# A change to a kernel

A Trainium2 kernel in Tile for eight cores. Each change is traced through the code before it is run; then its result is given, and at the end why.

## The inputs

From the reference program:

~~~python
D_MODEL = 1024
BATCH = 1
SEQ = 1024
DEPTH = 1
EXPAND = 2
D_INNER = EXPAND * D_MODEL
D_CONV = D_INNER // 2
D_RET = D_INNER - D_CONV
RET_HEADS = 4
RET_QK_DIM = 256
RET_V_DIM = D_RET // RET_HEADS
CONV_WIDTH = 31
CHUNK = 128
ROPE_BASE = 10000.0
NORM_EPS = 1e-6
N_IN = 3 * D_CONV + 2 * RET_HEADS * RET_QK_DIM + 2 * D_RET
kernel_name = "hybrid_conformer_conv_retention_adaln"
_first_inputs = setup_float32
_narrow_inputs = setup_float32
_drawn_inputs = setup_float32
def setup_float32(seed: int = 0) -> dict:
    key = jax.random.key(0)
    ks = jax.random.split(key, 16)
    f32 = jnp.float32
    nrm = lambda k, shape, s: jax.random.normal(k, shape, f32) * s
    return {
        "x": nrm(ks[0], (BATCH, SEQ, D_MODEL), 1.0),
        "c": nrm(ks[1], (BATCH, D_MODEL), 1.0),
        "ada_w": nrm(ks[2], (DEPTH, D_MODEL, 3 * D_MODEL), 0.5 * D_MODEL ** -0.5),
        "ada_b": nrm(ks[3], (DEPTH, 3 * D_MODEL), 0.02),
        "norm_g": 1.0 + nrm(ks[4], (DEPTH, D_MODEL), 0.02),
        "w_in": nrm(ks[5], (DEPTH, D_MODEL, N_IN), D_MODEL ** -0.5),
        "conv_w": nrm(ks[6], (DEPTH, CONV_WIDTH, D_CONV), CONV_WIDTH ** -0.5),
        "conv_b": nrm(ks[7], (DEPTH, D_CONV), 0.02),
        "conv_ln_g": 1.0 + nrm(ks[8], (DEPTH, D_CONV), 0.02),
        "conv_ln_b": nrm(ks[9], (DEPTH, D_CONV), 0.02),
        "conv_pw": nrm(ks[10], (DEPTH, D_CONV, D_CONV), D_CONV ** -0.5),
        "ret_gn_g": 1.0 + nrm(ks[11], (DEPTH, D_RET), 0.02),
        "ret_gn_b": nrm(ks[12], (DEPTH, D_RET), 0.02),
        "w_out": nrm(ks[13], (DEPTH, D_INNER, D_MODEL), D_INNER ** -0.5),
        "final_g": 1.0 + nrm(ks[14], (D_MODEL,), 0.02),
    }
def setup_float32(seed=0):
    import zlib
    import numpy as np
    out = dict(_first_inputs(seed))
    spreads = {}
    factors = {'ada_b': 3.791,
     'norm_g': 8.0,
     'conv_b': 27.429,
     'conv_ln_g': 41.248,
     'conv_ln_b': 39.522,
     'ret_gn_g': 27.845,
     'ret_gn_b': 27.975,
     'final_g': 8.34}
    for name, (base, spread) in spreads.items():
        noise = np.random.default_rng([zlib.crc32(name.encode()), seed]).standard_normal(out[name].shape)
        drawn = base * np.exp(spread * noise) if base else spread * noise
        out[name] = __import__('jax').numpy.asarray(drawn.astype(out[name].dtype))
    for name, factor in factors.items():
        out[name] = (out[name] * factor).astype(out[name].dtype)
    return out
def setup_float32(seed=0):
    out = dict(_narrow_inputs(seed))
    wider = {'conv_ln_g': 4.64, 'conv_ln_b': 4.65, 'ret_gn_g': 4.6, 'ret_gn_b': 4.6, 'final_g': 3.26}
    for name, times in wider.items():
        mean = out[name].mean()
        out[name] = (mean + times * (out[name] - mean)).astype(out[name].dtype)
    return out
def setup_float32(seed=0):
    import zlib
    import numpy as np
    out = dict(_drawn_inputs(seed))
    spreads = {}
    factors = {}
    for name, (base, spread) in spreads.items():
        noise = np.random.default_rng([zlib.crc32(name.encode()), seed]).standard_normal(out[name].shape)
        drawn = base * np.exp(spread * noise) if base else spread * noise
        out[name] = __import__('jax').numpy.asarray(drawn.astype(out[name].dtype))
    for name, factor in factors.items():
        out[name] = (out[name] * factor).astype(out[name].dtype)
    return out
def setup_inputs():
    return {k: jnp.asarray(v).astype(jnp.bfloat16) for k, v in setup_float32(0).items()}
~~~

## The kernel

This version passes the check below.

~~~python
import numpy as np
import ml_dtypes
import concourse.bass as bass
from concourse import mybir
from concourse.libnrt import (
    PhysicalAddress,
    get_dma_mask_from_physical,
    logical_to_physical_core_id,
)
F32 = mybir.dt.float32
BF = mybir.dt.bfloat16
ACT = mybir.ActivationFunctionType
ALU = mybir.AluOpType
POOL = mybir.EngineType.Pool
ALL = ("core_a", "core_b", "hbm")
GRP = ("core_b", "hbm")
EPS = 1e-6
NC = 448
def input_shard_spec():
    return {
        "ada_w": (None, None, ALL),
        "ada_b": (None, ALL),
        "x": (None, "core_a", None),
        "conv_w": (None, None, GRP),
        "conv_b": (None, GRP),
        "ret_gn_g": (None, GRP),
        "ret_gn_b": (None, GRP),
    }
def _tables():
    freq = 1.0 / (10000.0 ** np.linspace(0.0, 1.0, 128))
    out = np.zeros((8, 128, 4, 512), np.float64)
    coef = np.zeros((8, 128, 3), np.float32)
    for r in range(8):
        half, h = r // 4, r % 4
        g = 1.0 - 2.0 ** (-5.0 - h)
        loc = np.arange(512, dtype=np.float64)
        pos = loc + 512 * half
        th = freq[:, None] * pos[None, :]
        qd = g ** loc
        kd = g ** (-loc) / 16.0
        out[r, :, 0] = np.cos(th) * qd
        out[r, :, 1] = np.sin(th) * qd
        out[r, :, 2] = np.cos(th) * kd
        out[r, :, 3] = np.sin(th) * kd
        coef[r, :, 0] = half
        coef[r, :, 2] = 1 - half
        coef[r, :, 1] = half * g ** 512.0
    return out.astype(ml_dtypes.bfloat16), coef
def _consts():
    p = np.arange(128)
    c = np.zeros((128, NC), np.float32)
    c[:, 0:128] = np.eye(128)
    k = p[:, None] % 32
    c[:, 128:172] = (np.arange(44)[None, :] == p[:, None] // 32 + 34 - k) & (k < 31)
    c[:, 172:188] = 0.5 * (p[:, None] % 16 == np.arange(16)[None, :])
    c[:, 192:320] = p[:, None] <= p[None, :]
    c[:, 320:448] = k == p[None, :] % 32
    return c.astype(ml_dtypes.bfloat16)
class _Peers:
    def __init__(self, arm):
        self.rank = arm.logical % 8
        self.base = arm.logical - self.rank
        self.node = arm.node_id_4
        self.me = arm.pa.phys
    def phys(self, rank):
        return logical_to_physical_core_id(self.base + rank, self.node, trn_type="TRN2")
    def mask(self, rank):
        return get_dma_mask_from_physical(self.me, self.phys(rank))
    def dst(self, ap, rank, sem):
        pa = PhysicalAddress.from_phys(self.phys(rank))
        return bass.Dst(ap, rid=pa.rid, pnc=pa.pnc, write_sem=sem)
def _bits(mask, take, skip=0):
    on = [e for e in range(16) if mask >> e & 1][skip : skip + take]
    assert len(on) == take
    return sum(1 << e for e in on)
def kernel(tc, ins, outs):
    nc = tc.nc
    out = outs[0]
    tab_np, coef_np = _tables()
    tab_d = nc.inline_tensor(tab_np, name="rot_tables")
    coef_d = nc.inline_tensor(coef_np, name="core_coef")
    const_d = nc.inline_tensor(_consts(), name="consts")
    pe, act, dve, pool, sp = nc.tensor, nc.scalar, nc.vector, nc.gpsimd, nc.sync
    x, w_in = ins["x"], ins["w_in"]
    with (
        tc.sbuf_pool(name="sb", bufs=1) as sb,
        tc.psum_pool(name="pb", bufs=1) as pb,
    ):
        _n = [0]
        def T(shape, dt=BF, name=None, tag=None, bufs=1):
            _n[0] += 1
            nm = name or f"t{_n[0]}"
            return sb.tile(shape, dt, name=nm, tag=tag or nm, bufs=bufs)
        def PS(shape, dt=F32, tag="mm", bufs=5):
            _n[0] += 1
            return pb.tile(shape, dt, tag=tag, bufs=bufs, name=f"p{_n[0]}")
        def PSS(shape, dt=F32):
            return PS(shape, dt, tag="sm", bufs=2)
        modc = T([128, 8, 3], BF, "modc")
        A2 = T([128, 2, 8, 68], BF, "A2")
        ycin = T([128, 2, 8, 64], BF, "ycin")
        gcin = T([128, 4, 256], BF, "gcin")
        yrin = T([128, 4, 256], BF, "yrin")
        s_in = T([128, 512], BF, "s_in")
        out_b = [T([128, 2, 1024], BF, f"out_b{i}") for i in range(4)]
        with (
            tc.collective(
                replica_groups=[list(range(8))],
                shared_outs=[
                    modc[:], A2[:], ycin[:], gcin[:], yrin[:], s_in[:],
                    *[t[:] for t in out_b],
                ],
                sems=12,
            ) as cc,
            tc.manual_schedule(),
        ):
            sem_mod, sem_a, sem_yc, sem_gc, sem_yr, sem_st = cc.sems[:6]
            sem_out = cc.sems[6:]
            def group_send(dst_of, src_of, sem):
                for arm in tc.SwitchCoreId([POOL], n=256):
                    me = _Peers(arm)
                    first = me.rank // 4 * 4
                    cc.remote_dma_fused([
                        bass.RemoteDMATransfer(
                            dma_engine_mask=0xF << (4 * d),
                            srcs=[src_of(d)],
                            dsts=[me.dst(dst_of(me.rank % 4), first + d, sem.sem)],
                            alu_op=bass.HOSTGEN_ALU_COPY,
                        )
                        for d in range(4)
                    ])
            def pair_send(dst, src, sem):
                for arm in tc.SwitchCoreId([POOL], n=256):
                    me = _Peers(arm)
                    to = me.rank ^ 4
                    cc.remote_dma_fused([
                        bass.RemoteDMATransfer(
                            dma_engine_mask=_bits(me.mask(to), 8),
                            srcs=[src],
                            dsts=[me.dst(dst, to, sem.sem)],
                            alu_op=bass.HOSTGEN_ALU_COPY,
                        )
                    ])
            def after(ins, *others):
                for o in others:
                    tc.add_manual_dep(
                        ins.ins, o.ins.name,
                        mybir.DependencyInfo(mybir.DependencyClass.Sync, mybir.DependencyReason.DATA),
                        reason="paces the loads",
                    )
                return ins
            ada = T([128, 8, 384], tag="ada")
            adav = ins["ada_w"][0].rearrange("(p k) n -> p k n", k=8)
            craw = T([128, 8])
            cst = T([128, NC])
            adab = T([1, 384])
            xt = T([128, 4, 1024])
            sp.dma_start(out=ada[:, 0:4], in_=adav[:, 0:4])
            act.dma_start(out=craw[:], in_=ins["c"][0].rearrange("(p k) -> p k", k=8))
            for i in range(2):
                sp.dma_start(out=xt[:, i], in_=x[0, 128 * i : 128 * i + 128, :])
            sp.dma_start(out=ada[:, 4:8], in_=adav[:, 4:8])
            act.dma_start(out=adab[:], in_=ins["ada_b"][:, :])
            sp.dma_start(out=cst[:, 0:192], in_=const_d[:, 0:192])
            for i in range(2, 4):
                sp.dma_start(out=xt[:, i], in_=x[0, 128 * i : 128 * i + 128, :])
            ident, shifts, emask = cst[:, 0:128], cst[:, 128:172], cst[:, 172:188]
            causal = cst[:, 192:320]
            cw = T([128, 16, 4, 16])
            cw0 = T([31, 16, 16])
            pool.dma_start(out=cw0[:], in_=ins["conv_w"][0].rearrange("k (g c) -> k g c", c=16))
            vec = T([28, 128])
            pool.dma_start(out=vec[0:8], in_=ins["norm_g"][0].rearrange("(k p) -> k p", p=128))
            for n, nm in enumerate(("conv_ln_g", "conv_ln_b")):
                pool.dma_start(
                    out=vec[8 + 8 * n : 16 + 8 * n].rearrange("g (h c) -> g h c", h=8),
                    in_=ins[nm][0].rearrange("(h g c) -> g h c", h=8, c=16),
                )
            cbv = T([16, 16])
            pool.dma_start(out=cbv[:], in_=ins["conv_b"][0].rearrange("(g c) -> g c", c=16))
            for n, nm in enumerate(("ret_gn_g", "ret_gn_b")):
                pool.dma_start(
                    out=vec[24 + 2 * n : 26 + 2 * n],
                    in_=ins[nm][0].rearrange("(d p) -> d p", p=128),
                )
            pid = sp.partition_id()
            half = sp.snap(pid // 4)
            h = sp.snap(pid % 4)
            secs = {}
            queue = []
            def bulk(out, in_, *gates, depth=2):
                ins = sp.dma_start(out=out, in_=in_)
                after(ins, *gates, *queue[-depth:][: 1 if len(queue) >= depth else 0])
                queue.append(ins)
                return ins
            def load_w(nm, s, *gates, split=False):
                t = T([128, 8, 256], BF, "w_" + nm, tag="wsec", bufs=7)
                src = w_in[0, :, bass.ds(h * 256 + 1024 * s, 256)].rearrange("(k p) n -> p k n", p=128)
                if split:
                    after(sp.dma_start(out=t[:, 0:4], in_=src[:, 0:4]), *gates)
                    bulk(t[:, 4:8], src[:, 4:8], *gates)
                else:
                    bulk(t[:], src, *gates)
                secs[nm] = t
            zt = T([128, 512])
            dve.memset(zt[:], 0.0)
            onecol = T([1, 1])
            dve.memset(onecol[:], 1.0)
            ones = T([128, 128])
            dve.memset(ones[:], 1.0)
            one_row = ones[0:1, :]
            dve.memset(cw[:], 0.0)
            wrev = T([128, 16, 40])
            epsc = T([128, 1], F32)
            pool.memset(epsc[:], EPS)
            mhalf = T([128, 2], F32)
            pool.memset(mhalf[:], -0.5)
            warm = PS([128, 512], tag="warm", bufs=1)
            def keep_warm(n):
                for _ in range(n):
                    pe.matmul(warm[:], zt[:, 0:128], zt[:], start=True, stop=True)
            keep_warm(9)
            ss = T([128, 4, 2], F32)
            rs = T([128, 4], F32)
            junk_a = T([128, 1024])
            junk_v = T([128, 512])
            ps_x = [[PS([128, 4, 256], BF) for _ in range(2)] for _ in range(2)]
            uT = T([128, 8, 512])
            pbs = []
            def evac(eng, hf, k):
                src, dst = ps_x[hf][k // 4][:, k % 4], uT[:, k, 256 * hf : 256 * hf + 256]
                sck, shk = shs[:, k : k + 1], shs[:, 8 + k : 9 + k]
                if eng is act:
                    act.activation(dst, src, ACT.Identity, scale=sck, bias=shk)
                else:
                    dve.tensor_scalar(
                        out=dst, in0=src, scalar1=sck, scalar2=shk, op0=ALU.mult, op1=ALU.add
                    )
            def part_b(hf, ks, n):
                for i, k in enumerate(ks):
                    for ct in range(2):
                        pe.matmul(
                            pbs[ct][:, 256 * hf : 256 * hf + 256],
                            secs["b"][:, k, 128 * ct : 128 * ct + 128],
                            uT[:, k, 256 * hf : 256 * hf + 256],
                            start=n + i == 0, stop=n + i == 7,
                        )
            def stat_x(i, n=704):
                act.activation(
                    junk_a[:, 0:n], xt[:, i, 0:n], ACT.Square, scale=1.0 / 32, accum_out=ss[:, i, 0:1]
                )
                dve.scalar_tensor_tensor(
                    out=junk_v[:, 0 : 1024 - n], in0=xt[:, i, n:1024], scalar=1.0 / 1024,
                    in1=xt[:, i, n:1024], op0=ALU.mult, op1=ALU.mult, accum_out=ss[:, i, 1:2],
                )
            def add_x(i):
                dve.scalar_tensor_tensor(
                    out=rs[:, i : i + 1], in0=ss[:, i, 0:1], scalar=EPS, in1=ss[:, i, 1:2],
                    op0=ALU.add, op1=ALU.add,
                )
            def pow_x(i):
                r = rs[:, i : i + 1]
                pool.tensor_tensor(out=r, in0=r, in1=mhalf[:, 0:1], op=ALU.pow)
            def root_x(i):
                r = rs[:, i : i + 1]
                act.activation(r, r, ACT.Abs_reciprocal_sqrt)
            def scale_x(i, parts=1, between=None):
                n = 8 // parts
                for p in range(parts):
                    part = xt[:, i, 128 * n * p : 128 * n * (p + 1)]
                    dve.tensor_scalar(
                        out=part, in0=part, scalar1=rs[:, i : i + 1], scalar2=None, op0=ALU.mult
                    )
                    for k in range(n * p, n * p + n):
                        pe.transpose(
                            ps_x[i // 2][k // 4][:, k % 4, 128 * (i % 2) : 128 * (i % 2) + 128],
                            xt[:, i, 128 * k : 128 * k + 128],
                            ident,
                        )
                    if between and p == 0:
                        between()
            cact = T([128, 8])
            act.activation(cact[:], craw[:], ACT.Silu)
            ps_m = PSS([128, 3])
            for j in range(3):
                pe.matmul(
                    ps_m[:, j : j + 1], adab[:, 128 * j : 128 * j + 128], onecol[:],
                    start=j == 0, stop=False,
                )
            for k in range(8):
                for j in range(3):
                    row_mm = pe.matmul(
                        ps_m[:, j : j + 1], ada[:, k, 128 * j : 128 * j + 128], cact[:, k : k + 1],
                        start=False, stop=k == 7 and j == 2,
                    )
            stat_x(0)
            add_x(0)
            pow_x(0)
            stat_x(1)
            root = T([128, 1], F32)
            act.activation(root[:], epsc[:], ACT.Abs_reciprocal_sqrt)
            add_x(1)
            pow_x(1)
            scale_x(0)
            def move_taps(i):
                dst = cw[32 * i : 32 * i + 31, :, i]
                if i < 2:
                    dve.tensor_copy(out=dst, in_=cw0[:])
                else:
                    pool.tensor_copy(out=dst, in_=cw0[:])
            for i in range(2):
                move_taps(i)
            mycol = T([128, 3])
            dve.tensor_copy(out=mycol[:], in_=ps_m[:])
            for arm in tc.SwitchCoreId([POOL], n=256):
                me = _Peers(arm)
                free, masks = 0xFFFF, {}
                for d in sorted(range(8), key=lambda d: d // 4 == me.rank // 4):
                    masks[d] = _bits(me.mask(d) & free, 2)
                    free &= ~masks[d]
                cc.remote_dma_fused([
                    bass.RemoteDMATransfer(
                        dma_engine_mask=masks[d],
                        srcs=[mycol[:]],
                        dsts=[me.dst(modc[:, me.rank], d, sem_mod.sem)],
                        alu_op=bass.HOSTGEN_ALU_COPY,
                    )
                    for d in range(8)
                ])
            W = T([128, 16, 5, 128])
            Wf = W[:].rearrange("p g j n -> p (g j n)").rearrange("p (i c) -> p i c", c=16)
            wrf = wrev[:].rearrange("p g i -> p (g i)")
            def build_w(eng, lo, hi):
                eng.tensor_tensor(
                    out=Wf[:, lo:hi],
                    in0=wrf[:, lo:hi].unsqueeze(2).to_broadcast([128, hi - lo, 16]),
                    in1=emask.unsqueeze(1).to_broadcast([128, hi - lo, 16]),
                    op=ALU.mult,
                )
            def rsqrt(dst, src, scale, n=1):
                dve.tensor_scalar(
                    out=dst, in0=src, scalar1=scale, scalar2=EPS, op0=ALU.mult, op1=ALU.add
                )
                pool.tensor_tensor(out=dst, in0=dst, in1=mhalf[:, 0:n], op=ALU.pow)
            load_w("b", 1, row_mm, split=True)
            load_w("a", 0)
            load_w("k", 4)
            load_w("v", 5)
            def taps():
                for g in range(16):
                    for i in range(2):
                        pe.matmul(
                            ps_w[g // 12][64 * i : 64 * i + 64, 40 * (g % 12) : 40 * (g % 12) + 40],
                            cw[:, g].rearrange("k s c -> k (s c)"),
                            shifts[:, 4 - 4 * i : 44 - 4 * i], start=True, stop=True,
                        )
            for i in range(2, 4):
                move_taps(i)
            ps_w = [PSS([128, 480]), PSS([128, 208])]
            scale_x(1)
            keep_warm(1)
            taps()
            vt = T([128, 44], F32)
            ps_v = ps_w[1][:, 160:204]
            pe.matmul(ps_v[:, 0:28], vec[:], ident[0:28, 0:28], start=True, stop=True)
            cb4 = T([16, 8, 16])
            pool.tensor_copy(out=cb4[:], in_=cbv[:].unsqueeze(1).to_broadcast([16, 8, 16]))
            pe.matmul(
                ps_v[:, 28:44], cb4[:].rearrange("g s c -> g (s c)"), ident[0:16, 0:16],
                start=True, stop=True,
            )
            ng, lng, lnb = vt[:, 0:8], vt[:, 8:16], vt[:, 16:24]
            gg, gb, cb = vt[:, 24:26], vt[:, 26:28], vt[:, 28:44]
            keep_warm(1)
            stat_x(2, 576)
            add_x(2)
            root_x(2)
            stat_x(3, 512)
            scale_x(2)
            act.activation(vt[:], ps_v, ACT.Copy)
            add_x(3)
            root_x(3)
            cc.wait_inc(sem_mod, 16, acquire=[modc[:]])
            mcol = modc[:].rearrange("p r j -> p (r j)")
            shs = T([128, 16], F32)
            dve.scalar_tensor_tensor(
                out=shs[:, 0:8], in0=mcol[:, 8:16], scalar=1.0, in1=ng, op0=ALU.add, op1=ALU.mult
            )
            dve.tensor_copy(out=shs[:, 8:16], in_=mcol[:, 0:8])
            for k in range(4):
                evac(act, 0, k)
            pbs += [PS([128, 512]), PS([128, 512], tag="warm", bufs=1)]
            scale_x(3, 2)
            for k in (4, 5, 6, 7):
                evac(dve, 0, k)
            part_b(0, (0, 4, 1, 5, 2, 6, 7, 3), 0)
            gate_row = tc.dram_tile([1, 1024], BF, name="gate_row")
            gate_b = T([128, 1024])
            act.dma_start(
                out=gate_row[:].rearrange("a (c p) -> p a c", p=128), in_=mcol[:, 16:24].unsqueeze(1)
            )
            act.activation(wrev[:, 0:12].rearrange("p g i -> p (g i)"), ps_w[0][:], ACT.Copy)
            act.activation(wrev[:, 12:16].rearrange("p g i -> p (g i)"), ps_w[1][:, 0:160], ACT.Copy)
            for k in (0, 1, 2):
                evac(act, 1, k)
            for k in (4, 5, 6, 7, 3):
                evac(dve, 1, k)
            act.activation(root[:], epsc[:], ACT.Silu)
            part_b(1, (4, 0, 5, 1, 6, 2, 7, 3), 0)
            pb0, pb1 = pbs
            sp.dma_start(out=gate_b[:], in_=gate_row[0].partition_broadcast(128))
            load_w("q", 3)
            tab = T([128, 4, 512])
            bulk(tab[:], tab_d[bass.ds(pid, 1)].rearrange("a p s t -> (a p) s t"))
            coef = T([128, 3], F32)
            sp.dma_start(out=coef[:], in_=coef_d[bass.ds(pid, 1)].rearrange("a p c -> (a p) c"))
            sp.dma_start(out=cst[:, 192:NC], in_=const_d[:, 192:NC])
            load_w("cg", 2)
            load_w("rg", 6)
            wo = T([128, 16, 1024])
            def load_wo(q, *gates, depth=2):
                bulk(
                    wo[:, 2 * q : 2 * q + 2],
                    ins["w_out"][0, 256 * q : 256 * q + 256, :].rearrange("(k p) n -> p k n", p=128),
                    *gates,
                    depth=depth,
                )
            for q in range(4):
                load_wo(q)
            pw = T([128, 8, 1024])
            for hh in range(8):
                bulk(
                    pw[16 * hh : 16 * hh + 16],
                    ins["conv_pw"][0, 128 * hh : 128 * hh + 128, :].rearrange(
                        "(g c) n -> c g n", c=16
                    ),
                    depth=4 if hh > 1 else 2,
                )
            def proj_part(ps, nm, ct, lo, hi, order=range(8)):
                for n in range(lo, hi):
                    k = order[n]
                    pe.matmul(
                        ps[:], secs[nm][:, k, 128 * ct : 128 * ct + 128], uT[:, k],
                        start=n == 0, stop=n == 7,
                    )
            def proj(nm, ct, order=range(8)):
                ps = PS([128, 512])
                proj_part(ps, nm, ct, 0, 8, order)
                return ps
            ag = T([128, 8, 2, 64])
            th = T([128, 512])
            def glu(ct, pb_, pa_):
                act.activation(th[:], pb_[:], ACT.Tanh, scale=0.5)
                dve.scalar_tensor_tensor(
                    out=ag[:, :, ct],
                    in0=th[:].rearrange("p (t s) -> p s t", s=8),
                    scalar=1.0,
                    in1=pa_[:].rearrange("p (t s) -> p s t", s=8),
                    op0=ALU.add, op1=ALU.mult,
                )
            def shuffle(ct, sem, halo=None):
                for arm in tc.SwitchCoreId([POOL], n=256):
                    me = _Peers(arm)
                    to, free, moves = me.rank ^ 4, 0xFFFF, []
                    for s in range(8) if halo else ():
                        mask = _bits(me.mask(to), 1, s)
                        free &= ~mask
                        moves.append(
                            bass.RemoteDMATransfer(
                                dma_engine_mask=mask,
                                pieces=[
                                    (
                                        [hal_out[16 * q : 16 * q + 16, s, c]],
                                        [
                                            me.dst(
                                                A2[16 * s : 16 * s + 16, c, q, 0:4], to, sem_a.sem
                                            )
                                        ],
                                    )
                                    for q in range(8)
                                    for c in range(2)
                                ],
                                alu_op=bass.HOSTGEN_ALU_COPY,
                            )
                        )
                    each = 1 if halo else 2
                    for s in range(8):
                        moves.append(
                            bass.RemoteDMATransfer(
                                dma_engine_mask=_bits(free, each, each * s),
                                pieces=[
                                    (
                                        [ag[16 * q : 16 * q + 16, s, ct]],
                                        [
                                            me.dst(
                                                A2[16 * s : 16 * s + 16, ct, q, 4:68],
                                                me.rank, sem.sem,
                                            )
                                        ],
                                    )
                                    for q in range(8)
                                ],
                                alu_op=bass.HOSTGEN_ALU_COPY,
                            )
                        )
                    cc.remote_dma_fused(moves)
            def build(eng, lo, hi, step):
                for i in range(lo, hi, step):
                    build_w(eng, i, min(hi, i + step))
            build(pool, 0, 216, 72)
            pa0 = proj("a", 0)
            glu(0, pb0, pa0)
            shuffle(0, sem_a)
            build(dve, 400, 520, 120)
            build(pool, 216, 360, 72)
            pa1 = proj("a", 1)
            glu(1, pb1, pa1)
            hal_out = T([128, 8, 2, 4])
            dve.tensor_scalar(
                out=hal_out[:], in0=ag[:, :, :, 60:64], scalar1=coef[:, 2:3], scalar2=None,
                op0=ALU.mult,
            )
            shuffle(1, sem_a, True)
            build(dve, 520, 640, 120)
            build(pool, 360, 400, 40)
            A2f = A2[:].rearrange("p c q t -> p (c q) t")
            def scale_wo(eng, kt):
                eng.tensor_tensor(out=wo[:, kt], in0=wo[:, kt], in1=gate_b[:], op=ALU.mult)
            def rotary(pss, cs, sn, between=None):
                raw = T([128, 2, 512], tag="raw")
                for d in range(2):
                    act.activation(raw[:, d], pss[d][:], ACT.Copy)
                t1, t2, o = T([128, 2, 512], tag="t1"), T([128, 2, 512], tag="t2"), T([128, 2, 512])
                for d in range(2):
                    dve.tensor_tensor(out=t1[:, d], in0=raw[:, d], in1=tab[:, cs], op=ALU.mult)
                    dve.tensor_tensor(out=t2[:, d], in0=raw[:, d], in1=tab[:, sn], op=ALU.mult)
                    if d == 0 and between:
                        between()
                dve.tensor_tensor(out=o[:, 0], in0=t1[:, 0], in1=t2[:, 1], op=ALU.subtract)
                dve.tensor_tensor(out=o[:, 1], in0=t1[:, 1], in1=t2[:, 0], op=ALU.add)
                return o
            kr = rotary([proj("k", 0), proj("k", 1)], 2, 3)
            v16 = T([128, 4, 256])
            for ii in range(2):
                ps = PS([128, 2, 256])
                for i in range(2):
                    for k in range(8):
                        t0 = 128 * (2 * ii + i)
                        pe.matmul(
                            ps[:, i], uT[:, k, t0 : t0 + 128], secs["v"][:, k],
                            start=k == 0, stop=k == 7,
                        )
                act.activation(v16[:, 2 * ii : 2 * ii + 2], ps[:], ACT.Copy)
            for kt in range(3):
                scale_wo(pool, kt)
            ps_k = PS([128, 4, 256], BF)
            for j in range(4):
                for d in range(2):
                    pe.transpose(
                        ps_k[:, j, 128 * d : 128 * d + 128], kr[:, d, 128 * j : 128 * j + 128], ident
                    )
            kn = T([128, 4, 256])
            act.activation(kn[:], ps_k[:], ACT.Copy)
            y16 = T([128, 16, 64])
            def conv(ct):
                ps = PS([128, 8, 64])
                for q in range(8):
                    g = 8 * ct + q
                    for j in range(5):
                        pe.matmul(
                            ps[:, q], W[:, g, 4 - j], A2f[:, g, j : j + 64],
                            start=j == 0, stop=j == 4,
                        )
                return dve.tensor_tensor(
                    out=y16[:, 8 * ct : 8 * ct + 8],
                    in0=ps[:],
                    in1=cb[:, 8 * ct : 8 * ct + 8].unsqueeze(2).to_broadcast([128, 8, 64]),
                    op=ALU.add,
                )
            cc.wait_inc(sem_a, 32, acquire=[A2[:]])
            conv(0)
            conv(1)
            for arm in tc.SwitchCoreId([POOL], n=256):
                me = _Peers(arm)
                first, r = me.rank // 4 * 4, me.rank % 4
                cc.remote_dma_fused([
                    bass.RemoteDMATransfer(
                        dma_engine_mask=0xF << (4 * d),
                        pieces=[
                            (
                                [y16[16 * (d + 4 * u) : 16 * (d + 4 * u) + 16, 8 * ct : 8 * ct + 8]],
                                [
                                    me.dst(
                                        ycin[32 * r + 16 * ct : 32 * r + 16 * ct + 16, u],
                                        first + d, sem_yc.sem,
                                    )
                                ],
                            )
                            for u in range(2)
                            for ct in range(2)
                        ],
                        alu_op=bass.HOSTGEN_ALU_COPY,
                    )
                    for d in range(4)
                ])
            ps_S = [PS([128, 2, 256]) for _ in range(2)]
            for jj in range(2):
                for d in range(2):
                    for j in range(2):
                        pe.matmul(
                            ps_S[jj][:, d], kn[:, 2 * jj + j, 128 * d : 128 * d + 128],
                            v16[:, 2 * jj + j], start=j == 0, stop=j == 1,
                        )
            sa, s16 = T([128, 512]), T([128, 512])
            act.activation(sa[:], ps_S[0][:].rearrange("p d v -> p (d v)"), ACT.Copy)
            dve.tensor_tensor(
                out=s16[:], in0=ps_S[1][:].rearrange("p d v -> p (d v)"), in1=sa[:], op=ALU.add
            )
            pair_send(s_in[:], s16[:], sem_st)
            for kt in range(3, 6):
                scale_wo(dve, kt)
            mark = T([1, 1])
            sent = pool.memset(mark[:], 0.0)
            for kt in (6, 7):
                scale_wo(pool, kt)
            for q in range(4, 8):
                load_wo(q, sent, depth=8)
            xr = T([128, 4, 256])
            mine = x[0].rearrange("(b t u q) (i n) -> q i u b t n", b=2, u=2, q=4, i=4)[bass.ds(h, 1)]
            for i in range(4):
                ld = sp.dma_start(
                    out=xr[32 * i : 32 * i + 32].rearrange("t (u b) n -> t u b n", u=2),
                    in_=mine[:, i].rearrange("q u b t n -> (q t) u b n"),
                )
                after(ld, queue[-1])
            fg4 = T([128, 256])
            for i in range(4):
                sp.dma_start(
                    out=fg4[32 * i : 32 * i + 32],
                    in_=ins["final_g"][256 * i : 256 * i + 256].partition_broadcast(32),
                )
            lnt = T([128, 3, 8, 128], tag="ada")
            dd, d2, z = lnt[:, 0], lnt[:, 1], lnt[:, 2]
            def order_y():
                cc.wait_inc(sem_yc, 16, acquire=[ycin[:]])
                dve.tensor_copy(
                    out=dd.rearrange("p g (u t) -> p g u t", u=2),
                    in_=ycin[:].rearrange("p u g t -> p g u t"),
                )
            qr = rotary([proj("q", 0), proj("q", 1)], 0, 1, order_y)
            def gate(sg, ct, ps):
                act.activation(
                    sg[:, :, ct, :].rearrange("p q (u t) -> p q u t", u=2),
                    ps[:].rearrange("p (t u q) -> p q u t", u=2, q=4), ACT.Silu,
                )
            sgc, sgr = T([128, 4, 2, 128]), T([128, 4, 2, 128])
            act.activation(d2, dd, ACT.Square)
            gate(sgr, 0, proj("rg", 0))
            ps_ln = PSS([128, 2])
            for n, src in enumerate((dd, d2)):
                for g in range(8):
                    pe.matmul(
                        ps_ln[:, n : n + 1], src[:, g], ones[:, 0:1], start=g == 0, stop=g == 7
                    )
            lnm, lne, rstd = T([128, 1], F32), T([128, 1], F32), T([128, 1], F32)
            dve.tensor_scalar(
                out=lnm[:], in0=ps_ln[:, 0:1], scalar1=1.0 / 1024, scalar2=None, op0=ALU.mult
            )
            dve.tensor_scalar(
                out=lne[:], in0=ps_ln[:, 1:2], scalar1=1.0 / 1024, scalar2=EPS,
                op0=ALU.mult, op1=ALU.add,
            )
            dve.scalar_tensor_tensor(
                out=lne[:], in0=lnm[:], scalar=lnm[:], in1=lne[:], op0=ALU.mult, op1=ALU.subtract
            )
            dve.tensor_scalar(
                out=rstd[:], in0=lne[:], scalar1=-1.0, scalar2=EPS, op0=ALU.mult, op1=ALU.max
            )
            pool.tensor_tensor(out=rstd[:], in0=rstd[:], in1=mhalf[:, 0:1], op=ALU.pow)
            for kt in (8, 9):
                scale_wo(pool, kt)
            ps_rg1 = PS([128, 512])
            proj_part(ps_rg1, "rg", 1, 0, 3)
            P = []
            for jb in range(4):
                lo, hi = 128 * jb, 256 * (jb // 2) + 256
                n = hi - lo
                ps = PS([128, n])
                for d in range(2):
                    pe.matmul(
                        ps[:], kr[:, d, lo : lo + 128], qr[:, d, lo:hi], start=d == 0, stop=d == 1
                    )
                p = T([128, n])
                dve.tensor_tensor(out=p[:, 0:128], in0=ps[:, 0:128], in1=causal, op=ALU.mult)
                if n > 128:
                    act.activation(p[:, 128:n], ps[:, 128:n], ACT.Copy)
                P.append(p)
            proj_part(ps_rg1, "rg", 1, 3, 7)
            dgs, rows_ln = T([128, 2, 128]), T([128, 2, 128])
            dve.tensor_scalar(out=dgs[:, 0], in0=ident, scalar1=rstd[:], scalar2=None, op0=ALU.mult)
            dve.tensor_scalar(
                out=dgs[:, 1], in0=ident, scalar1=rstd[:], scalar2=lnm[:], op0=ALU.mult, op1=ALU.mult
            )
            ps_r = PSS([128, 256])
            pe.matmul(ps_r[:], ones[:], dgs[:].rearrange("p n t -> p (n t)"), start=True, stop=True)
            act.activation(rows_ln[:].rearrange("p n t -> p (n t)"), ps_r[:], ACT.Copy)
            proj_part(ps_rg1, "rg", 1, 7, 8)
            rb, mr = (rows_ln[:, n].unsqueeze(1).to_broadcast([128, 8, 128]) for n in range(2))
            cc.wait_inc(sem_st, 8, acquire=[s_in[:]])
            s_use = T([128, 2, 2, 256])
            dve.tensor_scalar(
                out=s_use[:, 0].rearrange("p d v -> p (d v)"), in0=s_in[:], scalar1=coef[:, 1:2],
                scalar2=None, op0=ALU.mult,
            )
            dve.tensor_tensor(
                out=s_use[:, 1].rearrange("p d v -> p (d v)"),
                in0=s_use[:, 0].rearrange("p d v -> p (d v)"), in1=sa[:], op=ALU.add,
            )
            dve.tensor_tensor(out=dd, in0=dd, in1=rb, op=ALU.mult)
            dve.tensor_tensor(out=dd, in0=dd, in1=mr, op=ALU.subtract)
            gate(sgr, 1, ps_rg1)
            def silu_z(lo, hi):
                for g in range(lo, hi):
                    act.activation(
                        z[:, g], dd[:, g], ACT.Silu, scale=lng[:, g : g + 1], bias=lnb[:, g : g + 1]
                    )
            silu_z(0, 8)
            on = T([128, 4, 256], tag="raw")
            mv = T([128, 4, 2], F32)
            rv = T([128, 4], F32)
            ps_o = []
            for ii in range(2):
                ps = PS([128, 2, 256])
                ps_o.append(ps)
                for i2 in range(2):
                    i = 2 * ii + i2
                    for jb in range(2 * ii, i + 1):
                        pe.matmul(
                            ps[:, i2], P[jb][:, 128 * (i - jb) : 128 * (i - jb) + 128], v16[:, jb],
                            start=jb == 2 * ii, stop=False,
                        )
                    for d in range(2):
                        pe.matmul(
                            ps[:, i2], qr[:, d, 128 * i : 128 * i + 128], s_use[:, ii, d],
                            start=False, stop=d == 1,
                        )
                for i2 in range(2):
                    i = 2 * ii + i2
                    st = T([128, 6], F32)
                    dve.bn_stats(out=st[:], in_=ps[:, i2])
                    dve.bn_aggr(out=mv[:, i], in_=st[:])
                rsqrt(rv[:, 2 * ii : 2 * ii + 2], mv[:, 2 * ii : 2 * ii + 2, 1], 1.0, 2)
            scale_wo(pool, 10)
            ps_cg0 = proj("cg", 0)
            for i in range(4):
                dve.tensor_scalar(
                    out=on[:, i], in0=ps_o[i // 2][:, i % 2], scalar1=mv[:, i, 0:1],
                    scalar2=rv[:, i : i + 1], op0=ALU.subtract, op1=ALU.mult,
                )
            ps_cg1 = proj("cg", 1)
            gate(sgc, 0, ps_cg0)
            gate(sgc, 1, ps_cg1)
            group_send(
                lambda r: gcin[:, r], lambda d: sgc[:, d].rearrange("p c t -> p (c t)"), sem_gc
            )
            for kt in (11, 12):
                scale_wo(dve, kt)
            scale_wo(pool, 13)
            ps_t = PS([128, 2, 4, 128], BF)
            for i in range(4):
                for d in range(2):
                    pe.transpose(ps_t[:, d, i], on[:, i, 128 * d : 128 * d + 128], ident)
            yrn = T([128, 4, 2, 128], tag="t1")
            for d in range(2):
                act.activation(
                    yrn[:, :, d, :].rearrange("p q (u t) -> p q u t", u=2),
                    ps_t[:, d].rearrange("p i t -> p (i t)").rearrange(
                        "p (t u q) -> p q u t", u=2, q=4
                    ),
                    ACT.Identity, scale=gg[:, d : d + 1], bias=gb[:, d : d + 1],
                )
            yr = T([128, 4, 256])
            dve.tensor_tensor(
                out=yr[:].rearrange("p q n -> p (q n)"),
                in0=yrn[:].rearrange("p q d t -> p (q d t)"),
                in1=sgr[:].rearrange("p q d t -> p (q d t)"),
                op=ALU.mult,
            )
            group_send(lambda r: yrin[:, r], lambda d: yr[:, d], sem_yr)
            scale_wo(pool, 15)
            cc.wait_inc(sem_gc, 16, acquire=[gcin[:]])
            yc = T([128, 8, 128])
            gflat = gcin[:].rearrange("p h (c t) -> p (h c) t", c=2)
            ps_p = [PS([128, 4, 128]) for _ in range(2)]
            for mm in range(2):
                for g in range(8):
                    for m in range(4):
                        c = 512 * mm + 128 * m
                        pe.matmul(
                            ps_p[mm][:, m], pw[:, g, c : c + 128], z[:, g],
                            start=g == 0 and m == 0, stop=g == 7 and m == 3,
                        )
                dve.tensor_tensor(
                    out=yc[:, 4 * mm : 4 * mm + 4], in0=ps_p[mm][:],
                    in1=gflat[:, 4 * mm : 4 * mm + 4], op=ALU.mult,
                )
                if mm == 0:
                    scale_wo(dve, 14)
            yrf = yrin[:].rearrange("p h (d t) -> p (h d) t", d=2)
            ps_y = [PS([128, 256]) for _ in range(4)]
            same = T([128, 128], F32)
            act.activation(same[:], cst[:, 320:448], ACT.Copy)
            act.activation(root[:], epsc[:], ACT.Abs_reciprocal_sqrt)
            def wout(pc, lhs, rhs, first=False, last=False):
                for i in range(4):
                    pe.matmul(
                        ps_y[pc][32 * i : 32 * i + 32], lhs[:, 32 * pc : 32 * pc + 32],
                        rhs[:, 256 * i : 256 * i + 256], start=first, stop=last,
                    )
            def sem_of(pc, f):
                return sem_out[pc if pc < 2 else 2 * pc - 2 + f]
            fs, ft = T([128, 4], F32), T([128, 4], F32)
            yg = T([128, 4, 256], F32)
            fin = T([128, 4, 256])
            ysum = T([128, 2, 256], F32)
            y_of = [ysum[:, 0], ysum[:, 1], ps_y[2][:], ps_y[3][:]]
            def finish_a(pc):
                if pc < 2:
                    dve.tensor_tensor(out=y_of[pc], in0=ps_y[pc][:], in1=xr[:, pc], op=ALU.add)
                act.activation(
                    junk_a[:, 0:256], y_of[pc], ACT.Square, scale=1.0 / 32,
                    accum_out=fs[:, pc : pc + 1],
                )
            def finish_b(pc):
                f = ft[:, pc : pc + 1]
                ps = PSS([128, 1])
                for i in range(4):
                    pe.matmul(
                        ps[32 * i : 32 * i + 32], same[:, 32 * i : 32 * i + 32], fs[:, pc : pc + 1],
                        start=True, stop=True,
                    )
                act.activation(f, ps[:], ACT.Abs_reciprocal_sqrt, bias=epsc[:])
                dve.tensor_tensor(out=yg[:, pc], in0=y_of[pc], in1=fg4[:], op=ALU.mult)
                dve.tensor_scalar(
                    out=fin[:, pc], in0=yg[:, pc], scalar1=f, scalar2=None, op0=ALU.mult
                )
            cc.wait_inc(sem_yr, 16, acquire=[yrin[:]])
            terms = [(n, kt) for kts in (range(4), range(4, 8)) for n in range(2) for kt in kts]
            for pc in range(4):
                for j, (n, kt) in enumerate(terms):
                    if pc and j == (7 if pc == 3 else 10):
                        finish_b(pc - 1)
                    if pc > 1 and j == 8:
                        for i in range(4):
                            pe.matmul(
                                ps_y[pc][32 * i : 32 * i + 32], ident[:, 32 * i : 32 * i + 32],
                                xr[:, pc], start=False, stop=False,
                            )
                    wout(pc, (yrf if n else yc)[:, kt], wo[:, 8 * n + kt], first=j == 0, last=j == 15)
                finish_a(pc)
            finish_b(3)
            for arm in tc.SwitchCoreId([POOL], n=256):
                me = _Peers(arm)
                r = me.rank
                each = 4 if r < 4 else 2
                q = r % 4
                for pc in range(3 if r == 0 else 4):
                    cc.remote_dma_fused([
                        bass.RemoteDMATransfer(
                            dma_engine_mask=_bits(me.mask(0), each, each * i),
                            srcs=[fin[32 * i : 32 * i + 32, pc]],
                            dsts=[
                                me.dst(
                                    out_b[pc][
                                        32 * q : 32 * q + 32, r // 4, 256 * i : 256 * i + 256
                                    ],
                                    0, sem_of(pc, r // 4).sem,
                                )
                            ],
                            alu_op=bass.HOSTGEN_ALU_COPY,
                        )
                        for i in range(4)
                    ])
            for arm in tc.SwitchCoreId([POOL, mybir.EngineType.SP], n=256):
                me = _Peers(arm)
                if me.rank != 0:
                    continue
                rows = out[0].rearrange("(f t u q) d -> f u t q d", f=2, u=2, q=4)
                for pc in range(4):
                    if pc == 3:
                        pool.dma_start(
                            out=rows[0, 1, 32:64, 0].rearrange("t (i n) -> i t n", i=4),
                            in_=fin[:, 3],
                        )
                    for f in range(2):
                        lo = 32 if pc == 3 and f == 0 else 0
                        buf = out_b[pc][lo:128, f]
                        if pc > 1:
                            n = (32 if f else 64) - lo // 2
                            cc.wait_inc(sem_of(pc, f), n, acquire=[buf])
                        elif f == 0:
                            cc.wait_inc(sem_of(pc, f), 96, acquire=[out_b[pc][:]])
                        nc.sync.dma_start(
                            out=rows[
                                f, pc // 2, 32 * (pc % 2) : 32 * (pc % 2) + 32, lo // 32 :
                            ].rearrange("t q d -> q t d"),
                            in_=buf,
                        )
~~~

## The check

Each version is built for the chip and then run in the instruction-level simulator with its race detector on. The run must end, and the outputs must be finite and agree with the reference within bounds. A version can fail by a data race, a semaphore race, a deadlock, NaN or inf, wrong values, a read of memory that it has not written, or a refusal by the build. The simulator fills memory that was never written with NaN and refuses most reads of bytes that still belong to an earlier tile. Tile gives a tile its slot at its first write; tiles of one tag take their slots in the order in which the code first writes them, while other ready work may be reordered; a deadlock over slots is found when the kernel is built.

## Change 1, to the kernel above

~~~diff
--- before.py
+++ after.py
@@ -220,10 +220,10 @@
                 for _ in range(n):
                     pe.matmul(warm[:], zt[:, 0:128], zt[:], start=True, stop=True)
             keep_warm(9)
-            ss = T([128, 4, 2], F32)
+            ss = T([128, 4, 3], F32)
             rs = T([128, 4], F32)
             junk_a = T([128, 1024])
-            junk_v = T([128, 512])
+            junk_v, junk_w = T([128, 512]), T([128, 576])
             ps_x = [[PS([128, 4, 256], BF) for _ in range(2)] for _ in range(2)]
             uT = T([128, 8, 512])
             pbs = []
@@ -253,11 +253,26 @@
                     out=junk_v[:, 0 : 1024 - n], in0=xt[:, i, n:1024], scalar=1.0 / 1024,
                     in1=xt[:, i, n:1024], op0=ALU.mult, op1=ALU.mult, accum_out=ss[:, i, 1:2],
                 )
+            def stat_3():
+                act.activation(
+                    junk_a[:, 0:448], xt[:, 3, 0:448], ACT.Square, scale=1.0 / 32,
+                    accum_out=ss[:, 3, 0:1],
+                )
+                for eng, n, lo, hi in ((dve, 1, 448, 736), (pool, 2, 736, 1024)):
+                    eng.scalar_tensor_tensor(
+                        out=junk_w[:, lo - 448 : hi - 448], in0=xt[:, 3, lo:hi], scalar=1.0 / 1024,
+                        in1=xt[:, 3, lo:hi], op0=ALU.mult, op1=ALU.mult,
+                        accum_out=ss[:, 3, n : n + 1],
+                    )
             def add_x(i):
                 dve.scalar_tensor_tensor(
                     out=rs[:, i : i + 1], in0=ss[:, i, 0:1], scalar=EPS, in1=ss[:, i, 1:2],
                     op0=ALU.add, op1=ALU.add,
                 )
+                if i == 3:
+                    dve.tensor_tensor(
+                        out=rs[:, 3:4], in0=rs[:, 3:4], in1=ss[:, 3, 2:3], op=ALU.add
+                    )
             def pow_x(i):
                 r = rs[:, i : i + 1]
                 pool.tensor_tensor(out=r, in0=r, in1=mhalf[:, 0:1], op=ALU.pow)
@@ -375,7 +390,7 @@
             stat_x(2, 576)
             add_x(2)
             root_x(2)
-            stat_x(3, 512)
+            stat_3()
             scale_x(2)
             act.activation(vt[:], ps_v, ACT.Copy)
             add_x(3)
@@ -822,10 +837,10 @@
             fs, ft = T([128, 4], F32), T([128, 4], F32)
             yg = T([128, 4, 256], F32)
             fin = T([128, 4, 256])
-            ysum = T([128, 2, 256], F32)
-            y_of = [ysum[:, 0], ysum[:, 1], ps_y[2][:], ps_y[3][:]]
+            ysum = T([128, 3, 256], F32)
+            y_of = [ysum[:, 0], ysum[:, 1], ysum[:, 2], ps_y[3][:]]
             def finish_a(pc):
-                if pc < 2:
+                if pc < 3:
                     dve.tensor_tensor(out=y_of[pc], in0=ps_y[pc][:], in1=xr[:, pc], op=ALU.add)
                 act.activation(
                     junk_a[:, 0:256], y_of[pc], ACT.Square, scale=1.0 / 32,
@@ -850,7 +865,7 @@
                 for j, (n, kt) in enumerate(terms):
                     if pc and j == (7 if pc == 3 else 10):
                         finish_b(pc - 1)
-                    if pc > 1 and j == 8:
+                    if pc == 3 and j == 9:
                         for i in range(4):
                             pe.matmul(
                                 ps_y[pc][32 * i : 32 * i + 32], ident[:, 32 * i : 32 * i + 32],
~~~

### Trace

1. The diff, hunk by hunk.
 - `ss` grows from `[128, 4, 2]` to `[128, 4, 3]` F32; a new bf16 tile `junk_w` `[128, 576]` is added.
 - New `stat_3`: ACT sums columns 0:448 of `xt[:, 3]`, DVE 448:736 and Pool 736:1024, into `ss[:, 3, 0]`, `[1]` and `[2]`.
 - `add_x(3)` gets a second DVE add, of `ss[:, 3, 2:3]` into `rs[:, 3:4]`.
 - `stat_x(3, 512)` becomes `stat_3()`.
 - `ysum` goes from 2 to 3 rows; `y_of[2]` moves from `ps_y[2]` in PSUM to SBUF; `finish_a` adds `xr` on DVE for pc 0, 1 and 2.
 - The identity matmuls that add `xr` now run only for pc == 3, at j == 9.

2. Do the three spans cover the row once? 0:448 is 448 columns, 448:736 is 288, 736:1024 is 288; the total is 1024. ACT squares x/32, giving x²/1024; the other two use scalar 1/1024 times x times x. The scales agree. `rs` becomes `ss0 + EPS + ss1`, then `+ ss2`; `root_x(3)` follows `add_x(3)` in the code. The mean square is complete before the root.

3. Scratch writes: `junk_w[:, lo - 448 : hi - 448]` is 0:288 for DVE and 288:576 for Pool, bytes 0–575 and 576–1151 of each partition. These are disjoint, and nobody reads them. The `ss` targets lie at bytes 36, 40 and 44 of the row (element 3·3 + n), also disjoint. For tiles 0 to 2 `ss[:, i, 2]` is never written; `add_x` reads it only under `if i == 3`. No NaN is picked up.

4. Could `scale_x(3, 2)` overwrite `xt[:, 3]` while Pool still reads it? `scale_x` multiplies by `rs[:, 3:4]`, whose last producer chain is Pool's `ss` column, the DVE add, then ACT's root. The overwrite therefore depends by data on Pool's accumulator, besides the write-after-read edge on the tile. The two DVE ops in `add_x(3)` form a same-engine read-after-write on a `[P, 1]` value; the Trainium skill's page on VectorE warns that its DRAIN does not make this safe. Here the value passes through a Tile tile as a tensor operand, so the dependency is tracked and a semaphore wait is emitted.

5. Pool's queue around the new instruction: before it come the `mycol` sends, `move_taps(2)` and `(3)`, and the `cb4` copy; after it comes `build(pool, 0, 216, 72)`, followed by the ag shuffle. The new op needs only the load of `xt[:, 3]` by `sp`, which has no gate on Pool. The `mycol` send is ahead of it, so `cc.wait_inc(sem_mod, 16, ...)` on every core is not delayed by it. No cycle appears.

6. Is the Pool op legal? `in0` and `in1` are SBUF bf16, `out` is SBUF bf16, and `accum_out` is SBUF fp32, so GpSimd's ban on PSUM is not touched and accumulation is in fp32. The scalar is an immediate. What remains is `accum_out` on a GpSimd `scalar_tensor_tensor`: the passing lines put that form on `dve` only, and Pool runs `tensor_tensor`, `tensor_copy` and `memset`. The Trainium skill's advanced details list a per-partition accumulator under the DVE; for GpSimd it does not say whether the form exists. This stays open as a build risk, without a printed line that refuses it.

7. Space, in bytes per partition, each tile padded to 32.
 - Shared buffers: 64 + 2176 + 3·2048 + 1024 + 16384 = 25792.
 - `ada` through `xt`: 6144 + 32 + 896 + 768 + 8192, reaching 41824.
 - `cw`, `cw0`, `vec`, `cbv`: 2848, reaching 44672; seven `wsec` slots 28672, reaching 73344.
 - `zt` through `mhalf` 2656; `ss`, `rs`, `junk_a`, `junk_v`, `uT` 11328, reaching 87328.
 - `cact`, `root`, `mycol` 96; `W` 20480; `vt`, `cb4`, `shs` 512; `gate_b`, `tab`, `coef` 6176, reaching 114592.
 - `wo` 32768 and `pw` 16384, reaching 163744; `ag`, `th`, `hal_out` 3200.
 - `raw`, `t1`, `t2`, two `o` 10240, reaching 177184; `v16`, `kn`, `y16`, `sa`, `s16` 8192.
 - `mark`, `xr`, `fg4`, `sgc`, `sgr` 6688, reaching 192064.
 - Three small LN tiles 96, `P` 1536, `dgs` and `rows_ln` 1024, `s_use` 2048, `mv`, `rv`, four `st` 192, reaching 196960.
 - `yr`, `yc`, `same`, `fs`, `ft` 4672; `yg` 4096; `fin` 2048; `ysum` 2048, reaching 209824.
 Growth is 32 + 1152 + 1024 = 2208, to 212032. The Trainium skill gives about 208 KiB usable. The sum fits by about 800 bytes, a thin margin.

8. The output tail, pc by pc.
 - pc 0 and 1 are as before.
 - pc 2: 16 `wout` terms, `first` at j 0 and `last` at j 15; no identity matmul now. `finish_a(2)` writes `ysum[:, 2] = ps_y[2] + xr[:, 2]`, one PSUM input and one SBUF input, and then ACT squares `ysum[:, 2]`. The residual is added exactly once.
 - pc 3: at j == 7 `finish_b(2)` runs and reads `y_of[2]`, already written. At j == 9 the identity matmuls accumulate `xr[:, 3]` with `start=False`, after j 0 opened every 32-partition quadrant and before j 15 closes it. `finish_a(3)` skips the DVE add. Again exactly once.
 - Partition layout: `ident[:, 32 * i : 32 * i + 32]` picked rows 32i to 32i+31 of `xr`, the same rows that the elementwise add uses. The values agree.

9. PSUM slots: `ps_y[2]` is now last read by DVE in `finish_a(2)`, earlier than before. Tag `mm` keeps its first-write order with 5 slots (`ps_p` two, then `ps_y` four), so no slot cycle is created. `finish_b(2)` multiplies two SBUF inputs that both start at partition 0, so no quadrant mismatch arises. Tile orders the DVE read and later TensorE writes of one bank.

10. Weighing: coverage, ordering, residual sums and slots all close, and space closes with about 800 bytes. The riskiest access is Pool's `accum_out=ss[:, 3, n : n + 1]`; its data side closes by the add of `ss[:, 3, 2:3]` ahead of `root_x(3)`, and only the legality of the accumulator on that engine is undecided. A refusal by the build is the main alternative; the forecast is a pass, with moderate confidence.

Verdict before the run: it passes the check (chance of passing: 60 in 100).

### Result

The version was refused by the build.

~~~text
ValueError: I-552: Engine Pool is invalid for TensorScalarPtr instruction. Must be DVE. A scalar_tensor_tensor runs only on the Vector engine (DVE), and the compiler refuses the program. Use nc.vector.scalar_tensor_tensor
~~~

## Trying a fix

Step 6 left this open: I-552 refuses Pool for TensorScalarPtr, the `scalar_tensor_tensor` that `stat_3` issues on `pool` for 736:1024. Pool's share needs `tensor_tensor`, with only the final accumulation on DVE; no other printed `scalar_tensor_tensor` runs on Pool.

~~~diff
--- before.py
+++ after.py
@@ -259,9 +259,17 @@
                     accum_out=ss[:, 3, 0:1],
                 )
-                for eng, n, lo, hi in ((dve, 1, 448, 736), (pool, 2, 736, 1024)):
-                    eng.scalar_tensor_tensor(
-                        out=junk_w[:, lo - 448 : hi - 448], in0=xt[:, 3, lo:hi], scalar=1.0 / 1024,
-                        in1=xt[:, 3, lo:hi], op0=ALU.mult, op1=ALU.mult,
-                        accum_out=ss[:, 3, n : n + 1],
+                dve.scalar_tensor_tensor(
+                    out=junk_w[:, 0:288], in0=xt[:, 3, 448:736], scalar=1.0 / 1024,
+                    in1=xt[:, 3, 448:736], op0=ALU.mult, op1=ALU.mult,
+                    accum_out=ss[:, 3, 1:2],
+                )
+                pool.tensor_tensor(
+                    out=junk_w[:, 288:576], in0=xt[:, 3, 736:1024], in1=xt[:, 3, 736:1024],
+                    op=ALU.mult,
+                )
+                for m in (144, 72):
+                    pool.tensor_tensor(
+                        out=junk_w[:, 288 : 288 + m], in0=junk_w[:, 288 : 288 + m],
+                        in1=junk_w[:, 288 + m : 288 + 2 * m], op=ALU.add,
                     )
             def add_x(i):
@@ -271,4 +279,8 @@
                 )
                 if i == 3:
+                    dve.scalar_tensor_tensor(
+                        out=junk_v[:, 0:72], in0=junk_w[:, 288:360], scalar=1.0 / 1024,
+                        in1=ones[:, 0:72], op0=ALU.mult, op1=ALU.mult, accum_out=ss[:, 3, 2:3],
+                    )
                     dve.tensor_tensor(
                         out=rs[:, 3:4], in0=rs[:, 3:4], in1=ss[:, 3, 2:3], op=ALU.add
~~~

Pool now runs only `tensor_tensor`, with mult as in `scale_wo` and two adds that fold 288 squares to 144 and 72. DVE sums those 72 with scale 1/1024 in the form `stat_x` uses, so all 1024 columns still count once. No tile grows. The bf16 folds round slightly, a small error in a mean of 1024 squares. The margin of about 800 bytes and the tail that the refusal hid remain the larger risks. Chance of passing: 83 in 100.

The patched version passed the check.

The run confirms that the patched version builds and agrees with the reference; it was not run on a chip. The patch cures the fault for the check. Step 6 had left only `accum_out` on Pool open, not the instruction itself, as the try's first sentence suggests. The patch takes both off Pool, so it is the message, not the passing run, that singles out the instruction. The patch gives up Pool's own accumulator: Pool squares and folds its span, and DVE adds the last 72 values, so Pool's share is only partly independent. Issuing 736:1024 on `dve` would also lift this refusal, without Pool's share, but that was not run. The `ysum` hunks pass here.

## Why change 1 failed

The deciding rule comes from the message: a `scalar_tensor_tensor` runs only on the Vector engine. Operand dtypes, shapes and memory do not enter into it, and the message does not mention `accum_out`. Before the change every such call was issued on `dve`, including the one in `stat_x` that served row 3, so no instruction broke the rule.

On a chip. The build refuses this version, so no program exists and nothing reaches a chip.

The trace in hindsight. Step 6 went wrong. It reached the right line, but asked whether `accum_out` on a GpSimd `scalar_tensor_tensor` exists, and "Is the Pool op legal?" was answered from operand memory and dtype. It noted that the passing lines put that form on `dve` only, but it never doubted the instruction without `accum_out`; step 10 likewise left only "the legality of the accumulator on that engine" undecided, and still forecast a pass. In the kernel before the change, Pool's compute calls are `memset`, `tensor_copy` and `tensor_tensor`; the changed line was the first of its kind on Pool. That is a strong warning, though the rule itself stands only in the message.

Step 7 holds on the points recounted: `s_use` is `[128, 2, 2, 256]` in bf16, which is 2048 bytes, as stated, and the list leaves out the three-part `lnt`, correctly, since it reuses tag `ada`; the growth of 32 + 1152 + 1024 = 2208 is right because `ss` goes from 32 to 64 padded bytes (32 to 48 bytes raw). The message of the refused build says nothing of the total, but the patched version keeps every tile size and builds, so the tiles fit.

To carry over. When a change moves an instruction to another engine, check that this very instruction exists there before checking its operands. A kernel that issues `scalar_tensor_tensor` only on `dve` is a reason to doubt it on Pool.
